# A change to a kernel

A Trainium2 kernel in raw Bass. Each change is traced through the code before it is run; then its result is given, and at the end why.

## The inputs

From the reference program:

~~~python
D_MODEL = 1024
BATCH = 1
SEQ = 256
DEPTH = 2
EPS = 1e-6
ROPE_THETA = 500000.0
Q_BLOCK = 128
D_FF = 2816
NEG_BIG = -1e30
FORCE_SCORE = 1e9
A_HEADS = 6
A_Q_RANK = 192
A_KV_RANK = 128
A_NOPE = 64
A_ROPE = 32
A_V = 64
B_HEADS = 6
B_KV_GROUPS = 2
B_HPG = B_HEADS // B_KV_GROUPS
B_DH = 64
B_ROT = B_DH // 4
CMP_LEN = 32
CMP_STRIDE = 16
SLC_LEN = 64
SLC_TOPN = 16
WINDOW = 512
C_HEADS = 4
C_DH = 32
C_ROT = C_DH // 4
MIX_WIDTH = A_HEADS * A_V + B_HEADS * B_DH + C_HEADS * 2 * C_DH
A_COLS = A_Q_RANK + A_KV_RANK + A_ROPE
B_COLS = B_HEADS * B_DH + 6 * B_KV_GROUPS * B_DH + 3 * B_HEADS
C_COLS = 3 * C_HEADS * 2 * C_DH
IN_COLS = A_COLS + B_COLS + C_COLS
DEPTH_2 = 1
D_MIX = 2 * D_MODEL
D_SSD = D_MIX // 2
D_SC = D_MIX - D_SSD
SSD_HEADDIM = 64
SSD_HEADS = D_SSD // SSD_HEADDIM
SSD_GROUPS = 4
SSD_HPG = SSD_HEADS // SSD_GROUPS
SSD_STATE = 128
SSD_CONV = 4
D_XBC = D_SSD + 2 * SSD_GROUPS * SSD_STATE
CHUNK = 128
SC_GROUPS = 16
SC_CONV = 3
N_META = 16
TOP_K = 2
def setup_inputs(seed=0):
    out = dict(first_inputs(seed))
    for name, value in second_inputs(seed + 1).items():
        if name != "x":
            out[name + "_2"] = value
    return out
def setup_inputs(seed=0):
    import zlib
    import numpy as np
    out = dict(_drawn_inputs(seed))
    spreads = {}
    factors = {'mla_q_norm': 6.252,
     'mla_kv_norm': 6.299,
     'nsa_pe_k': 5.56,
     'diff_sub_norm': 3.485,
     'ssd_conv_b_2': 2.965,
     'ssd_norm_2': 3.706,
     'sc_norm_2': 3.328,
     'norm_ffn_2': 3.145,
     'router_group_b_2': 4.363,
     'router_expert_b_2': 4.185,
     'norm_final_2': 2.833}
    for name, (base, spread) in spreads.items():
        noise = np.random.default_rng([zlib.crc32(name.encode()), seed]).standard_normal(out[name].shape)
        drawn = base * np.exp(spread * noise) if base else spread * noise
        out[name] = jnp.asarray(drawn.astype(out[name].dtype))
    for name, factor in factors.items():
        out[name] = (out[name] * factor).astype(out[name].dtype)
    return out
~~~

## The kernel

This version passes the check below. Parts that the changes do not touch are left out, as marked.

~~~python
from contextlib import ExitStack
import numpy as np
import concourse.bass as bass
from concourse import mybir
F32 = mybir.dt.float32
F32R = mybir.dt.float32r
BF16 = mybir.dt.bfloat16
I32 = mybir.dt.int32
ALU = mybir.AluOpType
ACT = mybir.ActivationFunctionType
AX = mybir.AxisListType.X
P = 128
# ... lines 13 to 106 left out
def build(nc, a, out):
    ctx = ExitStack()
    with ctx:
# ... lines 110 to 323 left out
        stacks_in = [sem(f"stacks_in_{n}") for n in "kv"]
# ... lines 325 to 363 left out
        def late_norm_act(act, i, gain, u=U1, unit=None):
# ... lines 365 to 369 left out
            if unit is not None:
                split_high(act, *unit)
# ... lines 372 to 491 left out
        def mlp_dve(dve, f, i, g, c0, vectors=False):
            def gate(g_, c, bank=G_BANK):
# ... lines 494 to 508 left out
            late_fold(dve, i)
            split_low(dve, g, c0 + 2)
            split_low(dve, g, c0 + 3)
            split_low(dve, g, c0 + 4)
            late_rstd(dve, i)
            gate(g, c0)
            product(g, c0 + 1, 0, first=True)
            low_step(0)
            gate(g, c0 + 2, G_BANK_1)
            split_low(dve, g, c0 + 5)
            product(g, c0 + 3, 1, bank=U_BANK_1)
            split_low(dve, g, c0 + 6)
            low_step(1)
            if vectors:
                dve.wait_ge(start_act, 1)
                dve.tensor_tensor(GG[:, :], GC[:, 48:56], GC[:, 56:64], ALU.mult)
                dve.tensor_tensor(GFE[:, :], GC[:, 48:56], GC[:, 48:56], ALU.mult)
                dve.tensor_copy(GNEXT[:, 0:KT], GC[:, 8:16])
                dve.tensor_tensor(GNEXT[:, KT:2 * KT], GC[:, 48:56], GC[:, 56:64], ALU.mult)
                dve.drain()
                dve.tensor_scalar(GFE[:, :], GFE[:, :], EPS, None, ALU.add)
                dve.wait_ge(consts_in, 32)
                for dst, src in CASTS:
                    dve.tensor_copy(dst[:, :], K[:, src])
            with dve.Fori(2, STEPS - 1) as it:
                split_low(dve, g + it, c0 + 1)
                gate(g + it, c0 - 1)
                split_low(dve, g + it, c0 + 2)
                product(g + it, c0, it)
                split_low(dve, g + it, c0 + 3)
                low_step(it)
            last = STEPS - 1
            split_low(dve, g, c0 + 3 * last + 1)
            gate(g, c0 + 3 * last - 1)
            split_low(dve, g, c0 + MLP_UNITS - 1)
            product(g, c0 + 3 * last, last)
            low_step(last, HH_LAST, HL_LAST)
            split_low(dve, g, c0 + MLP_UNITS)
        def mlp_residual(dve, f, g, c, i=None, gain=None):
            for j in range(4):
                if j < 3:
                    dve.wait_ge(bank_done, 3 * f + (j + 1))
                else:
                    dve.wait_ge(unit_used, used(g, c))
                dve.scalar_tensor_tensor(out=X[:, 2 * j:2 * j + 2, SEQ], in0=two(psum[:, j, :]), scalar=0.5,
                                         in1=X[:, 2 * j:2 * j + 2, SEQ], op0=ALU.mult, op1=ALU.add).then_inc(x_ready, 1)
                if gain is not None and j:
                    late_low(dve, i, j - 1, gain)
            if gain is not None:
                late_low(dve, i, 3, gain)
        SINGLES, PAIRS = 6, range(3, HEADS // 2)
        def pe_pair(p, after_o=(), lead=(), fill=()):
            h = 2 * p
            return [*lead] + ([f"s{h + 2}", f"s{h + 3}"] if lead else []) + [f"t{h}"] \
                + ([f"s{h + 2}", f"s{h + 3}"] if h < HEADS - 2 and not lead else []) + [f"o{h}", *after_o, f"t{h + 1}", *fill, f"o{h + 1}"]
        def act_pair(p, mid=(), late=()):
            h = 2 * p
            return [f"pt{h}"] + ([f"e{h + 2}"] if h < HEADS - 2 else []) + [*mid, f"pt{h + 1}", *late] \
                + ([f"e{h + 3}"] if h < HEADS - 2 else [])
        def dve_pair(p, mid=()):
            h = 2 * p
            return ([f"m{h + 2}", f"m{h + 3}"] if h < HEADS - 2 else []) + [*mid, f"ev{p}"] \
# ... lines 571 to 578 stand in the diff
                                           "s16", "s17", "o12", "t14", "o14", "t15", "o15"]
# ... lines 580 to 594 stand in the diff
                          + dve_pair(11, ("low4",)) + dve_pair(12) + ["low5"])
        pool_marks = Marks(sem("mixer_pool"), ["cos0", "cos1", "qcos", "cos2", "cos3", "cos4"])
        PM, AM, DM, LM = pe_marks, act_marks, dve_marks, pool_marks
        C1 = MLP_UNITS
        C2 = C1 + PROJ_UNITS
        C3 = C2 + OUT_UNITS
        C_A, C_NSA, C_C = 96 ** -0.5, 64 ** -0.5, 32 ** -0.5
        ROTS = [(slice(QB0, QB1 + 1), slice(0, 2), 1), (slice(QB2, KC + 1), slice(2, 4), 1),
                (slice(QC0, QC1 + 1), slice(6, 8), 2), (slice(KC0, KC1 + 1), slice(8, 10), 2),
                (slice(KS, KW + 1), slice(4, 6), 1)]
        ROT_UNIT = (2, 3, 4, 5, 7)
        PROJ_BANK = (0, 1, 0, 1, 0, 1, 0, 1, 0)
        TOKEN_UNITS = (6, 8)
        T_BANK, O_BANK = 6, 7
        ROPE = slice(64, 96)
        OUT_TILES = ((0, 1), (2, 6), (7,), (3,), (4,), (5,))
        OUT_WIDTH = [len(tiles) * D for tiles in OUT_TILES]
        OUT_OF = {k: (u, m) for u, tiles in enumerate(OUT_TILES) for m, k in enumerate(tiles)}
        def sparse_of(h):
            p, m = divmod(h - 14, 2)
            return p % 2, p // 2 + 3 * m
        def head_of(h):
            if h < 6:
                return QA[:, h, :], KA[:, h, :], VA, h * 64, C_A
            if h < 14:
                n, s = divmod(h - 6, 2)
                rows = slice((n % 2) * 64 + s * 32, (n % 2) * 64 + s * 32 + 32)
                return ROT[rows, R_QC + n // 2, :], ROT[rows, R_KC0 + n // 2, :], VB, 256 + n * 64, C_C
            kind, n = sparse_of(h)
            gq, j = divmod(n, 3)
            rows = slice(gq * 64, gq * 64 + 64)
            return ROT[rows, j, :], ROT[rows, R_KS + kind, :], VB, kind * 128 + gq * 64, C_NSA
        def small_loads(sp, l, group):
            if group == 0:
                sp.wait_ge(mixer_free, l + 1)
            one = bass.ds(l, 1)
            with nc.allow_non_contiguous_dma(reason="small vectors"):
                transfers = (
                    (WUQ[:, 0, :], a["mla_w_uq"][bass.ds(l * 192, 128), :]),
                    (WUQ[0:64, 1, :], a["mla_w_uq"][bass.ds(l * 192 + 128, 64), :]),
                    *[(WUKV[:, m * 384:m * 384 + 384].rearrange("p (h f) -> p h f", h=6),
                       a["mla_w_ukv"][bass.ds(l * 128, 128), :].rearrange("p (h m f) -> p m h f", h=6, m=2)[:, m]) for m in range(2)],
                    (PHI1[:, 0, :, :], a["nsa_phi_k1"][bass.ds(l * 2048, 2048), :].rearrange("(a p) e -> p a e", p=P)),
                    (PHI1[:, 1, :, :], a["nsa_phi_v1"][bass.ds(l * 2048, 2048), :].rearrange("(a p) e -> p a e", p=P)),
                    (PHI2[0:64, 0, :], a["nsa_phi_k2"][bass.ds(l * 64, 64), :]),
                    (PHI2[0:64, 1, :], a["nsa_phi_k2"][bass.ds(l * 64, 64), :]),
                    (PHI2[64:128, 0, :], a["nsa_phi_v2"][bass.ds(l * 64, 64), :]),
                    (PE2[:, 0, :], a["nsa_pe_k"][bass.ds(l * 16, 16), :].rearrange("a p -> p a")),
                    (PE2[:, 1, :], a["nsa_pe_v"][bass.ds(l * 16, 16), :].rearrange("a p -> p a")),
                    (GQ[:, 0:1], a["mla_q_norm"][one, 0:128].rearrange("a p -> p a")),
                    (GQ[0:64, 1:2], a["mla_q_norm"][one, 128:192].rearrange("a p -> p a")),
                    (GQ[:, 2:3], a["mla_kv_norm"][one, :].rearrange("a p -> p a")),
                    (LAMV[:, 0, :], a["diff_lq1"][one, :].to_broadcast([P, 32])),
                    (LAMV[:, 1, :], a["diff_lk1"][one, :].to_broadcast([P, 32])),
                    (LAMV[:, 2, :], a["diff_lq2"][one, :].to_broadcast([P, 32])),
                    (LAMV[:, 3, :], a["diff_lk2"][one, :].to_broadcast([P, 32])),
                    (SUBN[:, :], a["diff_sub_norm"][one, :].to_broadcast([P, 64])),
                )
                first, last = ((0, 4), (4, 5), (5, 6), (6, len(transfers)))[group]
                for dst, src in transfers[first:last]:
                    sp.dma_start(dst, src).then_inc(small_in, 16)
        SMALLS = 19
# ... lines 657 to 725 left out
        def mixer_pe(pe, l, g, i):
# ... lines 727 to 751 left out
            def first_half(j, ks=range(KT)):
                unit_ready(pe, g, C1 + j)
                if j - 2 in TOKEN_UNITS:
                    pe.wait_ge(AM.sem, AM.at("vb_c", l))
                elif j >= 2:
                    pe.wait_ge(DM.sem, DM.at(f"p{j - 2}", l))
                half_unit(j, 0, ks)
            def second_half(j, ks=range(KT)):
                half_unit(j, 1, ks).then_inc(unit_used, 1)
            def unit(j):
                first_half(j)
                second_half(j)
# ... lines 764 to 782 left out
            def joined(p):
                h = 2 * p
                pe.wait_ge(DM.sem, DM.at(f"c{p}", l))
                for n in range(3):
                    mm = pe.transpose(psum[:, T_BANK, n * P:n * P + P], PROB[:, h % 4, n * P:n * P + P], K[:, K_ID])
                mm.then_inc(PM.sem, PM.inc(f"t{h}"))
# ... lines 789 to 799 left out
            def next_scores(h):
                pe.wait_ge(DM.sem, DM.at(f"m{h - 1}", l))
                pair_scores(h)
            def head(h, between=lambda: None):
                transposed(h)
                between()
                if h == 4:
                    pe.wait_ge(DM.sem, DM.at("m5", l))
                    pair_scores(6)
                elif h < 4:
                    scores(h + 2)
                values(h)
# ... lines 812 to 848 left out
            second_half(1)
            first_half(2)
# ... lines 851 to 856 left out
                               start=(t == 0), stop=True, skip_group_check=True)
            mm.then_inc(PM.sem, PM.inc("stat"))
            second_half(2)
            unit(3)
            pe.wait_ge(small_in, SMALLS * 16 * (l + 1))
            pe.wait_ge(DM.sem, DM.at("cqn", l))
            for rows, n in ((slice(0, P), 0), (slice(0, 64), 1)):
                for h in range(6):
                    mm = pe.matmul(psum[0:96, 4 + h // 2, (h % 2) * T:(h % 2 + 1) * T], WUQ[rows, n, h * 96:h * 96 + 96],
                                   CQN[rows, n, :], start=(n == 0 and h % 2 == 0), stop=(n == 1), skip_group_check=True)
                    if n and h % 2:
                        mm.then_inc(PM.sem, PM.inc(f"uq{h // 2}"))
            unit(4)
            for j in range(3):
                if j % 2 == 0:
                    pe.wait_ge(AM.sem, AM.at(f"uq{j // 2}", l))
                mm = pe.matmul(psum[:, 4 + j // 2, (j % 2) * T:(j % 2 + 1) * T], WUKV[:, j * P:j * P + P],
                               CQN[:, 2, :], start=(j % 2 == 0), stop=True, skip_group_check=True)
            mm.then_inc(PM.sem, PM.inc("nope"))
            unit(5)
            pe.wait_ge(AM.sem, AM.at("nope", l))
            wv = WUKV[:, 384:768]
            for t in range(2):
                mm = pe.matmul(psum[:, 6 + t, 0:384], CQN[:, 2, t * P:t * P + P], wv, start=True, stop=True)
            mm.then_inc(PM.sem, PM.inc("mla_v"))
            pe.wait_ge(DM.sem, DM.at("ra", l))
            pe.wait_ge(keys_copied, 16 * (l + 1))
            scores(0)
            scores(1)
            pe.wait_ge(DM.sem, DM.at("blocks", l))
            for j in range(16):
                for n in range(2):
                    mm = pe.matmul(psum[n * 64:n * 64 + 64, 3, 0:30], PHI1[:, n, j, :],
                                   BLK[:, n, j, :, :].rearrange("p g c -> p (g c)"), start=(j == 0),
                                   stop=(j == 15), skip_group_check=True)
            mm.then_inc(PM.sem, PM.inc("h1"))
            first_half(6, EARLY)
            pe.wait_ge(AM.sem, AM.at("mla_v", l))
            head(0, lambda: half_unit(6, 0, LATE))
            head(1, lambda: half_unit(6, 1, EARLY))
            pe.wait_ge(DM.sem, DM.at("h1", l))
            pe.matmul(psum[:, 3, 384:414], PHI2[0:64, :, :].rearrange("p n d -> p (n d)"), H1[0:64, :], start=True, stop=True,
                      skip_group_check=True)
            for gq in range(2):
                for j in range(3):
                    mm = pe.matmul(psum[32 * j:32 * j + 15, 3, gq * 192 + j * 64:gq * 192 + j * 64 + 64],
                                   H1[64:128, gq * 15:gq * 15 + 15], PHI2[64:128, 0, :], start=False, stop=True,
                                   skip_group_check=True)
            mm.then_inc(PM.sem, PM.inc("kv_cmp"))
            head(2, lambda: second_half(6, LATE))
            head(3, lambda: first_half(7, EARLY))
            pe.wait_ge(AM.sem, AM.at("kv", l))
            for t in range(2):
                mm = pe.transpose(psum[:, 3, t * P:t * P + P], PROJ[:, CQ1, t * P:t * P + P], K[:, K_ID])
            mm.then_inc(PM.sem, PM.inc("gate_t"))
            head(4, lambda: half_unit(7, 0, LATE))
            pe.wait_ge(AM.sem, AM.at("gate", l))
            for n in range(6):
                for gq in range(2):
                    rows = slice(gq * 64, gq * 64 + 64)
                    mm = pe.matmul(psum[:, 2 + gq, n * 32:n * 32 + 32], ROT[rows, n % 3, n // 3 * P:n // 3 * P + P], KCMP[rows, :],
                                   start=(n == 0), stop=True, skip_group_check=True)
# ... lines 919 to 931 stand in the diff
            pe.wait_ge(DM.sem, DM.at("p7", l))
            tokens_to_features((0, 1), 1).then_inc(PM.sem, PM.inc("ot01"))
            pe.wait_ge(AM.sem, AM.at("t_cmp", l))
            for n in range(4):
                mm = pe.matmul(psum[:, 2 + n // 2, (n % 2) * 192:(n % 2) * 192 + 192], PCT[:, n, :], VBLK[:, n // 2, :],
                               start=(n % 2 == 0), stop=True, skip_group_check=True)
            mm.then_inc(PM.sem, PM.inc("o_cmp"))
            pe.wait_ge(AM.sem, AM.at("vb_b", l))
            tokens_to_features((2,), 0).then_inc(PM.sem, PM.inc("ot2"))
            joined(4)
            next_scores(12)
            values(8)
            out_tile(0, "cmp_out", range(4, KT))
            pe.wait_ge(DM.sem, DM.at("low2", l))
            out_part(0, range(0, 2))
            joined(5)
            pe.wait_ge(DM.sem, DM.at("rot4", l))
            next_scores(14)
            values(10)
            out_part(0, range(2, 4))
            out_part(1, range(0, 4))
            joined(6)
            next_scores(16)
            values(12)
            transposed(14)
            out_part(1, range(4, 6))
            values(14)
            transposed(15)
            out_part(1, range(6, KT))
            out_tile(2, "low2", range(0, 3))
            values(15)
            pair_begin(8)
            pe.wait_ge(DM.sem, DM.at("o_diff", l))
            feature_tile(6)
            transposed(17)
            out_part(2, range(3, KT))
            pe.wait_ge(DM.sem, DM.at("low6", l))
            values(17)
            pair_begin(9)
            feature_tile(7)
            transposed(19)
            out_tile(6, "low6")
            pe.wait_ge(DM.sem, DM.at("low7", l))
            values(19)
            pair_begin(10)
            feature_tile(3)
            transposed(21)
            out_tile(7, "low7")
            pe.wait_ge(DM.sem, DM.at("low3", l))
            values(21)
            pair_begin(11)
            pe.wait_ge(DM.sem, DM.at("tile4", l))
            feature_tile(4)
            transposed(23)
            out_tile(3, "low3")
            pe.wait_ge(DM.sem, DM.at("low4", l))
            values(23)
            pair_begin(12)
            transposed(25)
            unit_ready(pe, g, C2 + 4)
            out_part(4, range(0, 4))
            values(25)
# ... lines 994 to 998 left out
        def mixer_act(act, l, g):
            def high_of(n):
                split_high(act, g, C1 + n, UNIT if n < PROJ_UNITS else OUT_WIDTH[n - PROJ_UNITS] if n < PROJ_UNITS + OUT_UNITS else UNIT)
            def weights(h):
                act.wait_ge(DM.sem, DM.at(f"m{h}", l))
                for t, (c0, c1) in enumerate(((0, P), (P, 3 * P))):
                    ins = act.activation(PROB[:, h % 4, c0:c1], PROB[:, h % 4, c0:c1], ACT.Exp, bias=MX[:, h % 4, t:t + 1],
                                         scale=-1.0, accum_out=SUMS[:, h, t:t + 1])
                ins.then_inc(AM.sem, AM.inc(f"e{h}"))
            def probabilities(h):
                act.wait_ge(PM.sem, PM.at(f"t{h}", l))
                act.activation(PT[:, :], psum[:, T_BANK, 0:384], ACT.Copy).then_inc(AM.sem, AM.inc(f"pt{h}"))
            def token_values(j, mark, col):
                act.wait_ge(unit_used, used(g, C1 + j))
                for t in range(2):
                    ins = act.activation(VB[:, t, col:col + 256], psum[:, PROJ_BANK[j], t * 256:t * 256 + 256], ACT.Copy,
                                         scale=RSC[:, t:t + 1])
                ins.then_inc(AM.sem, AM.inc(mark))
            def head(h):
                probabilities(h)
                if h:
                    weights(h + 1)
            def feature_high(k):
                act.wait_ge(PM.sem, PM.at(f"ot{k}", l))
                act.activation(UH[:, k, :], psum[:, O_BANK, T:2 * T], ACT.Copy).then_inc(AM.sem, AM.inc(f"high{k}"))
            def out_high(mark, ready, k0, n, bank):
                act.wait_ge(PM.sem, PM.at(ready, l))
                act.activation(UH[:, k0:k0 + n, :], psum[:, bank, 0:n * T].rearrange("p (k t) -> p k t", k=n), ACT.Copy)\
                   .then_inc(AM.sem, AM.inc(mark))
            high_of(3)
            act.wait_ge(DM.sem, DM.at("p1", l))
            act.activation(CQN[:, :, :], PROJ[:, 0:3, :], ACT.Square).then_inc(AM.sem, AM.inc("sq"))
            high_of(4)
            act.wait_ge(PM.sem, PM.at("stat", l))
            act.activation(RTMP[:, 0:T], psum[:, 7, 0:T], ACT.Sqrt, scale=1.0 / 192, bias=eps[:, :])
            act.activation(RTMP[:, T:2 * T], psum[:, 7, T:2 * T], ACT.Sqrt, scale=1.0 / 128, bias=eps[:, :])\
               .then_inc(AM.sem, AM.inc("std"))
            high_of(5)
            act.wait_ge(DM.sem, DM.at("lam_in", l))
            act.activation(LAM[:, 2:4], LAM[:, 0:2], ACT.Exp).then_inc(AM.sem, AM.inc("lam"))
            high_of(6)
            for n in range(3):
                act.wait_ge(PM.sem, PM.at(f"uq{n}", l))
                act.activation(QA[:, 2 * n:2 * n + 2, :], two(psum[0:96, 4 + n, :]), ACT.Copy).then_inc(AM.sem, AM.inc(f"uq{n}"))
            high_of(7)
            act.wait_ge(PM.sem, PM.at("nope", l))
            both = psum[:, 4:6, :].rearrange("p b (j t) -> p (b j) t", j=2)
            for m in range(2):
                ins = act.activation(KA[0:64, m:6:2, :], both[m * 64:m * 64 + 64, 0:3, :], ACT.Copy)
            ins.then_inc(AM.sem, AM.inc("nope"))
            act.wait_ge(PM.sem, PM.at("mla_v", l))
            for t in range(2):
                ins = act.activation(VA[:, t, :], psum[:, 6 + t, 0:384], ACT.Copy)
            ins.then_inc(AM.sem, AM.inc("mla_v"))
            weights(0)
            weights(1)
            act.wait_ge(PM.sem, PM.at("h1", l))
            act.activation(H1[:, :], psum[:, 3, 0:30], ACT.Exp, scale=-1.0)\
               .then_inc(AM.sem, AM.inc("h1e"))
            high_of(8)
            head(0)
            head(1)
            act.wait_ge(PM.sem, PM.at("kv_cmp", l))
            for gq in range(2):
                rows = slice(gq * 64, gq * 64 + 64)
                act.activation(KCMP[rows, 0:15], psum[rows, 3, 384 + gq * 15:384 + gq * 15 + 15], ACT.Copy)
            for gq in range(2):
                for j in range(3):
                    ins = act.activation(VBLK[32 * j:32 * j + 15, gq, j * 64:j * 64 + 64],
                                         psum[32 * j:32 * j + 15, 3, gq * 192 + j * 64:gq * 192 + j * 64 + 64], ACT.Copy)
            ins.then_inc(AM.sem, AM.inc("kv"))
            head(2)
            head(3)
            token_values(6, "vb_c", 256)
# ... lines 1073 to 1090 stand in the diff
            weights(10)
            probabilities(8)
            out_high("high2", "ot2", 2, 1, 0)
            weights(11)
            weights(12)
            probabilities(10)
            weights(13)
            high_of(11)
            weights(14)
            probabilities(12)
            weights(15)
            probabilities(14)
            weights(16)
            act.wait_ge(DM.sem, DM.at("sub_sq", l))
            act.activation(DST[:, 8:16], DST[:, 0:8], ACT.Sqrt, scale=1.0 / 64, bias=eps[:, :])\
               .then_inc(AM.sem, AM.inc("sub_std"))
            probabilities(15)
            weights(17)
            probabilities(16)
            high_of(12)
            weights(18)
            feature_high(6)
            probabilities(17)
            weights(19)
            probabilities(18)
            weights(20)
            feature_high(7)
            probabilities(19)
            weights(21)
            probabilities(20)
            high_of(13)
            weights(22)
            feature_high(3)
            probabilities(21)
            weights(23)
            probabilities(22)
            high_of(14)
            weights(24)
            feature_high(4)
            probabilities(23)
            weights(25)
            probabilities(24)
            high_of(15)
            probabilities(25)
            out_high("high5", "ot5", 5, 1, T_BANK)
        def mixer_dve(dve, l, g, i):
            def low_of(n):
                split_low(dve, g, C1 + n, UNIT if n < PROJ_UNITS else OUT_WIDTH[n - PROJ_UNITS] if n < PROJ_UNITS + OUT_UNITS else UNIT)
            def projected(j):
                dve.wait_ge(unit_used, used(g, C1 + j))
                dve.tensor_tensor(PROJ[:, 2 * j:2 * j + 2, :], two(psum[:, PROJ_BANK[j], :]), RSTD2, ALU.mult)\
                   .then_inc(DM.sem, DM.inc(f"p{j}"))
            def rotated(n):
                _, tiles, table = ROTS[n]
                dve.wait_ge(swapped[n], (64 if table == 1 else 128) * (l + 1))
                dve.tensor_tensor(SWAP[n], SWAP[n], SIN[:, table:table + 1, :].to_broadcast([P, 2, T]), ALU.mult)
                dve.drain()
                dve.wait_ge(LM.sem, LM.at(f"cos{n}", l))
                dve.tensor_tensor(ROT[:, tiles, :], ROT[:, tiles, :], SWAP[n], ALU.add).then_inc(DM.sem, DM.inc(f"rot{n}"))
            def maxima(h):
                b = 4 + h % 2
                dve.wait_ge(PM.sem, PM.at(f"s{h}", l))
                dve.tensor_copy(MX[:, h % 4, 2:3], eps[:, :])
                for t, (c0, c1, m0) in enumerate(((0, P, K_MASK.start), (P, 3 * P, K_ZERO.start))):
                    ins = dve.tensor_tensor_reduce(out=PROB[:, h % 4, c0:c1], in0=psum[:, b, c0:c1], in1=K[:, m0:K_MASK.stop],
                                                   scale=-head_of(h)[4], scalar=3e38, op0=ALU.add, op1=ALU.min,
                                                   accum_out=MX[:, h % 4, t:t + 1])
                ins.then_inc(DM.sem, DM.inc(f"m{h}"))
            def weigh(p):
                dve.wait_ge(AM.sem, AM.at(f"e{2 * p + 1}", l))
                dve.reciprocal(SUMS[:, 2 * p:2 * p + 2, :], SUMS[:, 2 * p:2 * p + 2, :])
                dve.drain()
                if p >= 7:
                    kind, n = sparse_of(2 * p)
                    gates = GSIG[:, :, 3 * n + 1 + kind:3 * n + 11 + kind:9].rearrange("p t m -> p m t")
                    dve.tensor_tensor(SUMS[:, 2 * p:2 * p + 2, :], SUMS[:, 2 * p:2 * p + 2, :], gates, ALU.mult)
            def joined(p):
                h, n = 2 * p, p - 3
                dve.wait_ge(AM.sem, AM.at(f"e{h + 1}", l))
                dve.reciprocal(INV[:, n, :, :], SUMS[:, h:h + 2, :])
                dve.drain()
                dve.scalar_tensor_tensor(out=RATIO[:, n, :], in0=SUMS[:, h, :], scalar=LAM[:, 5:6], in1=INV[:, n, 1, :],
                                         op0=ALU.mult, op1=ALU.mult)
                dve.drain()
                for t, (c0, c1) in enumerate(((0, P), (P, 3 * P))):
                    ins = dve.scalar_tensor_tensor(out=PROB[:, h % 4, c0:c1], in0=PROB[:, (h + 1) % 4, c0:c1], scalar=RATIO[:, n, t:t + 1],
                                                   in1=PROB[:, h % 4, c0:c1], op0=ALU.mult, op1=ALU.add)
                ins.then_inc(DM.sem, DM.inc(f"c{p}"))
# ... lines 1179 to 1182 left out
            def evacuate(p):
                values = psum[:, O_BANK, 0:T].rearrange("p (m t d) -> p m t d", m=2, t=2)
                factors = SUMS[:, 2 * p:2 * p + 2, :].unsqueeze(3).to_broadcast([P, 2, 2, 64])
                dve.drain()
                dve.wait_ge(PM.sem, PM.at(f"o{2 * p + 1}", l))
                if p < 3:
                    dve.tensor_tensor(OCAT[:, :, p * P:p * P + P].rearrange("p t (m d) -> p m t d", m=2), values, factors, ALU.mult)\
                       .then_inc(DM.sem, DM.inc(f"ev{p}"))
                    return
                scaled = OTMP[:, :].rearrange("p (m t d) -> p m t d", m=2, t=2)
                dve.tensor_tensor(scaled, values, factors, ALU.mult).then_inc(DM.sem, DM.inc(f"ev{p}"))
                dve.drain()
                _, n = sparse_of(2 * p)
                o = OCAT[:, :, 384 + n * P:384 + n * P + P].rearrange("p t (m d) -> p m t d", m=2)
                ins = dve.tensor_tensor(o, o, scaled, ALU.add)
                if p % 2 == 0:
                    ins.then_inc(DM.sem, DM.inc(f"tile{(p - 8) // 2 + 3}"))
            def head(h):
                if h % 2:
                    weigh(h // 2)
                maxima(h + 2)
                if h % 2:
                    evacuate(h // 2)
            def pair_begin(p):
                weigh(p)
                if 2 * p < HEADS - 2:
                    maxima(2 * p + 2)
                    maxima(2 * p + 3)
# ... lines 1211 to 1219 left out
            low_of(3)
            projected(1)
            low_of(4)
# ... lines 1223 to 1225 left out
            dve.reciprocal(RTMP[:, :], RTMP[:, :])
            dve.drain()
            dve.scalar_tensor_tensor(out=CQN[:, 0, :], in0=PROJ[:, CQ0, :], scalar=GQ[:, 0:1], in1=RTMP[:, 0:T],
                                     op0=ALU.mult, op1=ALU.mult)
            dve.scalar_tensor_tensor(out=CQN[0:64, 1, :], in0=PROJ[0:64, CQ1, :], scalar=GQ[0:64, 1:2],
                                     in1=RTMP[0:64, 0:T], op0=ALU.mult, op1=ALU.mult)
            dve.scalar_tensor_tensor(out=CQN[:, 2, :], in0=PROJ[:, CKV, :], scalar=GQ[:, 2:3], in1=RTMP[:, T:2 * T],
                                     op0=ALU.mult, op1=ALU.mult).then_inc(DM.sem, DM.inc("cqn"))
            dve.drain()
            dve.tensor_tensor(RTMP[:, 0:32], LAMV[:, 0, :], LAMV[:, 1, :], ALU.mult)
            dve.tensor_tensor(RTMP[:, 32:64], LAMV[:, 2, :], LAMV[:, 3, :], ALU.mult)
            dve.drain()
            dve.tensor_reduce(LAM[:, 0:2], RTMP[:, 0:64].rearrange("p (n f) -> p n f", n=2), AX, ALU.add)\
               .then_inc(DM.sem, DM.inc("lam_in"))
            projected(2)
            low_of(5)
            projected(3)
            dve.drain()
            dve.wait_ge(tables, l + 1)
            dve.tensor_tensor(RTMP[ROPE, 0:T], PROJ[ROPE, CQ1, :], COS[ROPE, 0, :], ALU.mult)
            dve.wait_ge(key_swapped, 32 * (l + 1))
            dve.tensor_tensor(RTMP[ROPE, T:2 * T], KX[ROPE, :], SIN[ROPE, 0, :], ALU.mult)
            dve.drain()
            dve.tensor_tensor(KA[ROPE, 0, :], RTMP[ROPE, 0:T], RTMP[ROPE, T:2 * T], ALU.add)\
               .then_inc(DM.sem, DM.inc("kpe"))
            low_of(6)
            rotated(1)
            rotated(0)
            projected(4)
            dve.wait_ge(AM.sem, AM.at("lam", l))
            dve.tensor_tensor(LAM[:, 4:5], LAM[:, 3:4], LAM[:, 2:3], ALU.subtract)
            dve.tensor_scalar(LAM[:, 6:7], K[:, bass.ds(K_LAM.start + LAYERS + l, 1)], 1.0, None, ALU.mult)
            dve.drain()
            dve.tensor_tensor(LAM[:, 5:6], LAM[:, 4:5], K[:, bass.ds(K_LAM.start + l, 1)], ALU.subtract)
            dve.drain()
            dve.wait_ge(query_swapped, 32 * (l + 1))
            dve.tensor_tensor(QX[ROPE], QX[ROPE], SIN[ROPE, 0:1, :].to_broadcast([32, 6, T]), ALU.mult)
            dve.drain()
            dve.wait_ge(LM.sem, LM.at("qcos", l))
            dve.tensor_tensor(QA[ROPE, :, :], QCOS[ROPE, :, :], QX[ROPE], ALU.add).then_inc(DM.sem, DM.inc("ra"))
            for n in range(2):
                dve.wait_ge(stacks_in[n], 64 * (l + 1))
                st = STACK[:, n, :, :].rearrange("p g (c s) -> p s g c", s=16)
                for half in range(2):
                    ins = dve.tensor_tensor(BLK[:, n, 8 * half:8 * half + 8, :, :], st[:, 0:16:2, :, half:half + 15],
                                            PE2[:, n, 8 * half:8 * half + 8].unsqueeze(2).unsqueeze(3).to_broadcast([P, 8, 2, 15]),
                                            ALU.add)
            ins.then_inc(DM.sem, DM.inc("blocks"))
            low_of(7)
            projected(5)
            maxima(0)
            maxima(1)
            rotated(2)
            low_of(8)
            dve.wait_ge(AM.sem, AM.at("h1e", l))
            dve.tensor_scalar(H1[:, :], H1[:, :], 1.0, None, ALU.add).then_inc(DM.sem, DM.inc("h1a"))
            dve.drain()
            dve.reciprocal(H1[:, :], H1[:, :])
            dve.drain()
            dve.tensor_tensor(H1[:, :], H1[:, :], psum[:, 3, 0:30], ALU.mult)\
               .then_inc(DM.sem, DM.inc("h1"))
            head(0)
            head(1)
# ... lines 1289 to 1295 stand in the diff
            dve.reciprocal(GSIG[:, :, :], GSIG[:, :, :])
            cmp_flat = PCMP[:, :, :].rearrange("p n c -> p (n c)")
            dve.wait_ge(PM.sem, PM.at("s_cmp", l))
            dve.scalar_tensor_tensor(out=cmp_flat.rearrange("p (g c) -> p g c", g=2), in0=psum[:, 2:4, 0:192], scalar=C_NSA,
                                     in1=K[:, K_CMP].rearrange("p (g c) -> p g c", g=2), op0=ALU.mult, op1=ALU.add)
            dve.drain()
            dve.tensor_reduce(CSUM[:, :], PCMP[:, :, :], AX, ALU.max)
# ... lines 1303 to 1329 stand in the diff
                                        psum[:, 2 + gq, 0:384].rearrange("p (t j d) -> p t j d", t=2, j=3),
                                        COEF[:, gq * 6:gq * 6 + 6].rearrange("p (t j) -> p t j", t=2).unsqueeze(3).to_broadcast([P, 2, 3, 64]),
                                        ALU.mult)
            ins.then_inc(DM.sem, DM.inc("cmp_out"))
            out_low("low2", "high2", 2, 1, 0)
            maxima(12)
            joined(5)
            maxima(13)
            rotated(4)
            difference(4)
            maxima(14)
            joined(6)
            maxima(15)
            difference(5)
            low_of(11)
            maxima(16)
            weigh(7)
            maxima(17)
            difference(6)
            squares_of = RTMP[:, :].rearrange("p (h t d) -> p h t d", h=4, t=2)
            dve.drain()
            dve.tensor_tensor(squares_of, DIFF[:, :, :, :], DIFF[:, :, :, :], ALU.mult)
            dve.drain()
            dve.tensor_reduce(DST[:, 0:8].rearrange("p (h t) -> p h t", h=4), squares_of, AX, ALU.add)\
               .then_inc(DM.sem, DM.inc("sub_sq"))
            dve.wait_ge(AM.sem, AM.at("sub_std", l))
            dve.reciprocal(DST[:, 16:24], DST[:, 8:16])
            dve.drain()
            dve.tensor_scalar(DST[:, 16:24], DST[:, 16:24], LAM[:, 6:7], None, ALU.mult)
            dve.drain()
            dve.tensor_tensor(DIFF[:, :, :, :], DIFF[:, :, :, :],
                              DST[:, 16:24].rearrange("p (h t) -> p h t", h=4).unsqueeze(3).to_broadcast([P, 4, 2, 64]), ALU.mult)
            dve.drain()
            dve.tensor_tensor(OCAT[:, :, 768:1024].rearrange("p t (h d) -> p h t d", h=4), DIFF[:, :, :, :],
                              SUBN[:, :].unsqueeze(1).unsqueeze(1).to_broadcast([P, 4, 2, 64]), ALU.mult)\
               .then_inc(DM.sem, DM.inc("o_diff"))
            evacuate(7)
            pair_begin(8)
            low_of(12)
            feature_low(6)
            evacuate(8)
            pair_begin(9)
            feature_low(7)
            evacuate(9)
            pair_begin(10)
            low_of(13)
            feature_low(3)
            evacuate(10)
            pair_begin(11)
            low_of(14)
            feature_low(4)
            evacuate(11)
            pair_begin(12)
            low_of(15)
            evacuate(12)
            dve.drain().then_inc(mixer_free, 1)
            out_low("low5", "high5", 5, 1, T_BANK)
            gain = layer_gain(32, l)
            for j in range(4):
                if j < 3:
                    dve.wait_ge(PM.sem, PM.at(f"x{j}", l))
                else:
# ... lines 1392 to 1397 left out
            low_of(16)
# ... lines 1399 to 1433 left out
        EM = Marks(sem("hybrid_dve"), ["m_r", "wdt_l", "rs", "u0", "u1", "rs_t", "ul0", "ul1", "rstd0"]
                   + [x for j in range(8) for x in [f"x{j}"] + (["dt_raw", "dt_abs"] if j == 1 else []) + (["dt_r"] if j == 5 else [])]
                   + ["xdt0", "cums", "h0", "step", "sc0", "state0", "xdt1", "h1", "mt10", "mt11", "mt12", "mt13", "sc1", "scn0", "sc_low0",
# ... lines 1437 to 2231 left out
        def first_loads_sp(sp):
            sp.wait_ge(ssd_over, 1)
            sp.dma_start(GAINL[:, :], a["norm_final_2"].to_broadcast([P, D])).then_inc(gains_in, 16)
            for unit in list(expert_order())[0:5]:
                expert_load(sp, 0, *unit)
        def expert_sp(sp):
            order = list(expert_order())
            def load_some(q, group, units):
                g = G2 + q * (PASS_UNITS // 3)
                for unit in units:
                    sp.wait_ge(unit_low, 3 * g + (EU + unit_of(*unit) - RAWS + 4))
                    expert_load(sp, group, *unit)
# ... lines 2244 to 2293 left out
        def router_dve(dve):
# ... lines 2295 to 2299 left out
            def first_max(values, m, eq, m2, onehot):
# ... lines 2301 to 2306 left out
                dve.tensor_reduce(c(m2), c(eq, eq + 4), AX, ALU.max)
                dve.drain()
                return dve.tensor_tensor(c(onehot, onehot + 4), c(eq, eq + 4), wide(m2), ALU.is_equal)
# ... lines 2310 to 2757 left out
        def _(act):
            start_act_program(act)
            late_norm_act(act, 0, gain(0), unit=(0, 1))
            with act.Fori(0, LAYERS) as l:
# ... lines 2762 to 2771 left out
                late_norm_act(act, 3 * l + 3, next_gain(l), unit=(g, LAYER_UNITS + 1))
# ... lines 2773 to 2843 left out
~~~

## The check

Each version is built for the chip and then run in the instruction-level simulator with its race detector on. The run must end, and the outputs must be finite and agree with the reference within bounds. A version can fail by a data race, a semaphore race, a deadlock, NaN or inf, wrong values, a read of memory that it has not written, or a refusal by the build. The simulator fills memory that was never written with NaN and refuses most reads of bytes that still belong to an earlier tile. The race detector takes semaphore waits and drains, with what follows from them, as order. Queue order serves between TensorE's matmuls and transposes, except in the row-tile case below; on another engine it does not order a compute instruction's write after an earlier compute instruction's read, whatever the distance. It also counts as data races, when nothing orders them, two engines on one PSUM bank and 32-partition quadrant, reads included; two matmuls from different row tiles of one tiling mode into one bank and quadrant; and two Pool instructions in which different Q7 cores both read or both write the same 16 partitions, the cores being counted from each operand's start partition. A wait on an engine's compute instruction covers its earlier compute instructions. Most reads of SBUF or PSUM bytes last written under another tensor's name are refused, padding included.

## Change 1, to the kernel above

~~~diff
--- before.py
+++ after.py
@@ -571,8 +571,8 @@
                 + ([f"tile{(p - 8) // 2 + 3}"] if p in (8, 10, 12) else [])
         pe_marks = Marks(sem("mixer_pe"), ["stat", "uq0", "uq1", "uq2", "nope", "mla_v", "s0", "s1",
                                            "h1", "t0", "s2", "o0", "t1", "s3", "o1", "kv_cmp", "t2", "s4", "o2", "t3", "s5", "o3",
-                                           "gate_t", "t4", "s6", "s7", "o4", "s_cmp", "t5", "o5", "t_cmp",
-                                           "s8", "s9", "t6",
+                                           "gate_t", "t4", "s6", "s7", "o4", "s_cmp", "t5", "o5",
+                                           "s8", "s9", "t_cmp", "t6",
                                            "s10", "s11", "o6", "ot01", "o_cmp", "ot2", "t8",
                                            "s12", "s13", "o8", "t10",
                                            "s14", "s15", "o10", "t12",
@@ -580,15 +580,15 @@
                          + pe_pair(8, ("ot6",)) + pe_pair(9, ("ot7",)) + pe_pair(10, ("ot3",)) + pe_pair(11, ("ot4",)) + pe_pair(12)
                          + ["ot5", "x0", "x1", "x2"])
         act_marks = Marks(sem("mixer_act"), ["sq", "std", "lam", "uq0", "uq1", "uq2", "nope", "mla_v", "e0", "e1", "h1e", "pt0", "pt1", "e2",
-                                             "kv", "pt2", "e3", "pt3", "e4", "vb_c", "gate", "pt4", "e5", "e_cmp", "pt5", "e6", "e7", "t_cmp",
-                                             "e8", "e9", "vb_b", "pt6", "high01", "e10", "pt8", "high2", "e11",
+                                             "kv", "pt2", "e3", "pt3", "e4", "vb_c", "gate", "pt4", "e5", "pt5", "e6", "e_cmp", "e7",
+                                             "e8", "t_cmp", "e9", "vb_b", "pt6", "high01", "e10", "pt8", "high2", "e11",
                                              "e12", "pt10", "e13", "e14", "pt12", "e15", "pt14", "e16", "sub_std", "pt15", "e17"]
                           + act_pair(8, ("high6",)) + act_pair(9, ("high7",)) + act_pair(10, ("high3",))
                           + act_pair(11, ("high4",)) + act_pair(12) + ["high5"])
         dve_marks = Marks(sem("mixer_dve"), ["p0", "p1", "cqn", "lam_in", "p2", "p3", "kpe", "rot1", "rot0", "p4", "ra", "blocks", "p5",
-                                             "m0", "m1", "rot2", "h1a", "h1", "m2", "m3", "ev0", "rot3", "m4", "m5", "ev1", "s_cmp",
-                                             "m6", "p_cmp", "m7", "ev2", "p7",
-                                             "m8", "c3", "m9", "m10", "c4", "m11", "ev3", "low01", "cmp_out", "low2",
+                                             "m0", "m1", "rot2", "h1a", "h1", "m2", "m3", "ev0", "rot3", "m4", "m5", "ev1", "m6", "m7", "s_cmp",
+                                             "ev2", "p_cmp", "p7",
+                                             "c3", "m8", "m9", "c4", "m10", "m11", "ev3", "low01", "cmp_out", "low2",
                                              "m12", "c5", "m13", "rot4", "ev4", "m14", "c6", "m15", "ev5",
                                              "m16", "m17", "ev6", "sub_sq", "o_diff", "ev7"]
                           + dve_pair(8, ("low6",)) + dve_pair(9, ("low7",)) + dve_pair(10, ("low3",))
@@ -919,13 +919,14 @@
             mm.then_inc(PM.sem, PM.inc("s_cmp"))
             head(5, lambda: half_unit(7, 1, EARLY))
             second_half(7, LATE)
+            next_scores(8)
+            first_half(8)
             pe.wait_ge(DM.sem, DM.at("p_cmp", l))
             for n in range(4):
                 mm = pe.transpose(psum[0:96, 2, n * P:n * P + P],
                                   PCMP[:, 3 * n:3 * n + 3, :].rearrange("p j c -> p (j c)"), K[:, K_ID])
             mm.then_inc(PM.sem, PM.inc("t_cmp"))
-            next_scores(8)
-            unit(8)
+            second_half(8)
             joined(3)
             next_scores(10)
             values(6)
@@ -1073,18 +1074,18 @@
             act.wait_ge(PM.sem, PM.at("gate_t", l))
             act.activation(GSIG[:, :, :], psum[:, 3, 0:T].rearrange("p (t f) -> p t f", t=2)[:, :, 96:114], ACT.Exp, scale=-1.0)\
                .then_inc(AM.sem, AM.inc("gate"))
+            head(4)
             high_of(9)
-            head(4)
+            head(5)
             act.wait_ge(DM.sem, DM.at("s_cmp", l))
             act.activation(PCMP[:, :, :], PCMP[:, :, :], ACT.Exp).then_inc(AM.sem, AM.inc("e_cmp"))
-            head(5)
             weights(7)
+            weights(8)
             act.wait_ge(PM.sem, PM.at("t_cmp", l))
             act.activation(PCT[:, :, :], psum[0:96, 2, :].rearrange("p (n q) -> p n q", n=4), ACT.Copy)\
                .then_inc(AM.sem, AM.inc("t_cmp"))
+            weights(9)
             high_of(10)
-            weights(8)
-            weights(9)
             token_values(8, "vb_b", 0)
             probabilities(6)
             out_high("high01", "ot01", 0, 2, 1)
@@ -1289,7 +1290,8 @@
             rotated(3)
             head(2)
             head(3)
-            low_of(9)
+            maxima(6)
+            maxima(7)
             dve.wait_ge(AM.sem, AM.at("gate", l))
             dve.tensor_scalar(GSIG[:, :, :], GSIG[:, :, :], 1.0, None, ALU.add)
             dve.drain()
@@ -1303,27 +1305,29 @@
             dve.drain()
             dve.tensor_tensor(PCMP[:, :, :], PCMP[:, :, :], CSUM[:, :].unsqueeze(2).to_broadcast([P, 12, 32]), ALU.subtract)\
                .then_inc(DM.sem, DM.inc("s_cmp"))
-            head(4)
+            weigh(2)
+            evacuate(2)
+            low_of(9)
             dve.wait_ge(AM.sem, AM.at("e_cmp", l))
             dve.tensor_reduce(CSUM[:, :], PCMP[:, :, :], AX, ALU.add)
             dve.drain()
             dve.tensor_tensor(cmp_flat, cmp_flat, K[:, K_CMP01], ALU.mult).then_inc(DM.sem, DM.inc("p_cmp"))
             dve.reciprocal(CSUM[:, :], CSUM[:, :])
-            head(5)
             projected(7)
+            joined(3)
             maxima(8)
-            joined(3)
             maxima(9)
+            joined(4)
             low_of(10)
             for gq in range(2):
                 c = slice(gq * 6, gq * 6 + 6)
                 dve.tensor_tensor(COEF[:, c].rearrange("p (t j) -> p t j", t=2), CSUM[:, c].rearrange("p (t j) -> p t j", t=2),
                                   GSIG[:, :, gq * 9:gq * 9 + 9:3], ALU.mult)
             maxima(10)
-            joined(4)
             maxima(11)
             difference(3)
             out_low("low01", "high01", 0, 2, 1)
+            dve.drain()
             dve.wait_ge(PM.sem, PM.at("o_cmp", l))
             for gq in range(2):
                 ins = dve.tensor_tensor(OCAT[:, :, 384:768].rearrange("p t (j g d) -> p t j g d", j=3, g=2)[:, :, :, gq, :],
~~~

### Trace

1. Hunks in order.
   - PE marks: `t_cmp` moves from after `o5` to after `s9`.
   - ACT marks: `e_cmp` moves after `e6`, `t_cmp` after `e8`.
   - DVE marks: `m6`, `m7` move before `s_cmp`, `ev2` before `p_cmp`, and `c3` before `m8`; `c4` stays after `m9`, but `m10` now follows it.
   - `mixer_pe`: `next_scores(8)` (banks 4, 5) and `first_half(8)` (bank 0) come before the PCMP transposes (bank 2); `second_half(8)` comes after them.
   - `mixer_act`: `high_of(9)` follows `head(4)`, `head(5)` precedes the PCMP Exp, `weights(8)` precedes the PCT copy, `weights(9)` precedes `high_of(10)`.
   - `mixer_dve`, first part: `maxima(6)`, `maxima(7)` replace `low_of(9)`. Second part: `weigh(2)`, `evacuate(2)`, `low_of(9)` replace `head(4)`; `head(5)` goes; `joined(3)` and `joined(4)` move earlier; a drain is added before the `o_cmp` wait.

2. Does each mark list equal the order in which its engine increments?
   - PE: `head(4)` gives t4, s6, s7, o4; then s_cmp; `head(5)` gives t5, o5; then s8, s9, t_cmp, and `joined(3)` gives t6. The list agrees.
   - ACT: gate, pt4, e5, pt5, e6, e_cmp, e7, e8, t_cmp, e9, vb_b, pt6. It agrees; `high_of` has no mark.
   - DVE: m5, ev1, m6, m7, s_cmp, ev2, p_cmp, p7, c3, m8, m9, c4, m10, m11, ev3. It agrees.
   - The old `head(4)` was `maxima(6)`, and the old `head(5)` was `weigh(2)`, `maxima(7)`, `evacuate(2)`. All four calls are still made once, so no count is lost.

3. Is there a cycle of waits?
   - DVE `maxima(6)` waits s6. PE issues it in `head(4)` after t4 (e4, from the earlier `head(3)` on ACT) and `DM.at("m5")`, already incremented. s7 follows in the same call.
   - DVE then waits gate, which ACT gives after gate_t, before any PE `head(4)` work. DVE waits s_cmp, which needs o4, hence pt4; ACT reaches pt4 straight after gate.
   - ACT: e5 needs m5, pt5 needs t5, e6 needs m6; all are upstream. Then it waits DM s_cmp, and e_cmp follows.
   - DVE `weigh(2)` needs e5; `evacuate(2)` needs o5, which needs pt5, ahead of the s_cmp wait on ACT. `low_of(9)` can need `high_of(9)`, which sits between pt4 and pt5. Then e_cmp, then p_cmp.
   - PE `next_scores(8)` waits m7, done before s_cmp on DVE. `first_half(8)` waits vb_c, which ACT gives before gate. p_cmp needs neither s8 nor unit 8.
   - ACT `weights(8)` needs m8, which follows c3, which needs e7, the previous ACT entry. PE t_cmp does not need e8. ACT `weights(9)` needs m9, and s9 is already issued. DVE `joined(4)` needs e9, and m9 precedes it. The chain runs forward throughout.

4. Unit slots: the insides of `split_low`, `split_high` and `unit_ready` are left out. Can the later `low_of(9)`, or unit 8 split in two, starve a wait?
   - In the earlier order `high_of(9)` and `low_of(9)` came before pt4 and m6, so they cannot need unit 7's completion. They are only later now, and unit 6 completes in PE `head(2)`.
   - `first_half(8)` needs unit 8 halves, from `high_of(8)` and `low_of(8)`, both earlier.
   - `high_of(10)` follows e9. If it waits for unit 8, `second_half(8)` needs only p_cmp, which does not depend on it. `low_of(10)` follows c4 and depends on `high_of(10)`, which needs m9 at most. Nothing closes on itself.

5. PROB and MX slots, `h % 4`: can a maxima write over bytes still in use?
   - `maxima(6)` writes slot 2, read by t2 and e2. s6 comes after t4 on PE, and a wait on s6 covers t2, which followed e2. `maxima(7)`, slot 3, is covered by t3 in the same way.
   - `maxima(8)`, slot 0: s8 is now issued after t5, so t4 is covered. `maxima(9)`, slot 1: t5 precedes s9. `maxima(8)` runs after `joined(3)`, which uses slots 2 and 3 only.
   - `maxima(10)` writes slot 2 and `maxima(11)` slot 3, both used by DVE's own `joined(3)`. DVE queue order does not order a write after a read, but c3 → PE `joined(3)` → t6 → `next_scores(10)` → s10, s11 → DVE waits supply the order.
   - `joined(4)` reads slots 0 and 1 after `AM.at("e9")`, which covers e8. It uses n = 1 of INV and RATIO, so `joined(3)`'s entries are untouched.

6. PSUM banks.
   - Banks 4 and 5: `next_scores(8)` waits `DM.at("m7")`, covering both reads by `maxima(6)` and `maxima(7)`. Heads 8 and 9 use other row strips than 6 and 7, but that wait also separates those matmuls through m6 and m7.
   - Bank 0: `first_half(8)` waits vb_c, the ACT read of unit 6. Transposes in bank 2 between its halves cannot clear bank 0's bits: on the PSUM page of the Trainium skill a first matmul clears only its own 2 KiB bank.
   - Bank 2: s_cmp scores are read by DVE before the s_cmp mark, and the transposes wait for the later p_cmp. ACT reads bank 2 after PM t_cmp, and the o_cmp matmuls wait AM t_cmp. Bank 3 has no new user.
   - Bank 6: t6 waits c3, which waited e7, after pt5 on ACT. t8 needs bank 6 free of pt6; c4 now covers only e9, before pt6. Does PE supply the rest? `values(6)` stands before `joined(4)` on PE and its operand PT comes from pt6; the body of `values` is left out, but its place and `joined(4)`'s wait are unaltered, and e9 preceded pt6 before as well.
   - Bank 7: `evacuate(2)` waits o5. Bank 1: `ot01` waits p7, after the read by `projected(7)`.

7. DVE same-engine hazards, since drains moved. The Trainium skill's VectorE page states that a following instruction may read stale data without a wait.
   - CSUM: the subtract that reads the maximum and the later sum that overwrites it are separated by s_cmp → ACT Exp → `AM.at("e_cmp")`. The sum is drained before the reciprocal. The reciprocal to the COEF read formerly passed the drains of `head(5)`; now the drains in `joined(3)` and `joined(4)` stand between.
   - GSIG: the reciprocal is followed by the drains after the score step before COEF reads it.
   - COEF: the write is followed by maxima(10), maxima(11), `difference(3)`, `out_low`, then the read. `joined(4)`'s drains no longer lie there. `difference(3)` is unprinted, yet the new `dve.drain()` just before the o_cmp wait closes this by itself.
   - SUMS for heads 4 and 5: `weigh(2)` drains, and `evacuate` drains again, before the multiply reads them.
   - INV and RATIO from `joined(3)` are followed by `joined(4)`'s drains before `difference(3)`.

8. OCAT: `ot01` waits p7 and `ot2` comes later. ev2 still precedes p7 in DVE order, so columns 256 to 384 are written. PT: pt5 waits t5, after `values(4)` on PE; pt6 waits t6, after `values(5)`. VB is written by `token_values(8)` after `used(g, C1 + 8)`, now given by `second_half(8)`, so both halves are in. PCT's copy still follows t_cmp.

9. No new operand, shape or tile appears, so build rules and values are unaltered. All arithmetic is the same, in another order across independent buffers. The riskiest new access is the COEF read after `joined(4)` left the gap; `dve.drain()` before `dve.wait_ge(PM.sem, PM.at("o_cmp", l))` closes it. The remaining doubt lies in unprinted helpers. The forecast is a pass.

Verdict before the run: it passes the check (chance of passing: 88 in 100).

### Result

The version passed the check. It also gave the right result on a Trainium2 chip.

## Why change 1 passed

A near version failed with a data race:

~~~text
RaceCondition: Single-core race (core 0)
READ(COEF_81) without proper synchronization with prior op WRITE(COEF_81) which is DVE instruction #254, but this READ is only synchronized with DVE instructions through #250.
Prior Instruction I-9163 : DVE TensorTensor out=[dt.float32@COEF_81_set:[[12, 128], [1, 6]]] in=[dt.float32@CSUM_78_set:[[12, 128], [1, 6]], dt.float32@GSIG_77_set:[[36, 128], [18, 2], [3, 3]]] op=AluOpType.mult 
[cut]
~~~

From that version to this one:

~~~diff
--- before.py
+++ after.py
@@ -1328,4 +1328,5 @@
             difference(3)
             out_low("low01", "high01", 0, 2, 1)
+            dve.drain()
             dve.wait_ge(PM.sem, PM.at("o_cmp", l))
             for gq in range(2):
~~~

The order most easily lost is on DVE, between the `COEF` write and its read. The passing version before the change had `joined(4)` between them, after `maxima(10)`, and its `dve.drain()` lines ordered the two. The change moves `joined(4)` ahead of the write. What follows the write is `maxima(10)`, `maxima(11)`, `difference(3)` and `out_low`. The added `dve.drain()` before `dve.wait_ge(PM.sem, PM.at("o_cmp", l))` restores the order.

The near version differs in that line alone. Its message names the pair: the `COEF` write is DVE instruction #254, while the read is synchronized with DVE only through #250. So in that run neither the o_cmp wait nor `difference(3)`, whose body is not printed, supplied the order.

The deciding rule is on the VectorE page of the Trainium skill: the pipeline flush after each op does not make a same-engine read after a write safe. The check counts explicit drains and waits as order. Whether the near version would give wrong numbers on a chip is not shown; the same page reports that one intervening DVE operation removed the stale read where it was measured, and several stand between here.

The marks agree with the call order on PE, ACT and DVE, and each wait traced is met by an earlier increment.

The trace in hindsight. Step 7 decided it: it found that `joined(4)`'s drains "no longer lie there" and closed the gap with the new drain, the very line whose absence fails the near version. Step 4 rests on the left-out bodies of `split_low`, `split_high` and `unit_ready`. Step 6 leans on the unprinted `values` for bank 6. The pass settles those doubts for the simulator, and the correct chip run shows that the version works there. The near message also shows that the unprinted `difference(3)` did not order the `COEF` pair.

To carry over. When a block holding drains moves on VectorE, list each write and later read on that engine that stood on either side of it, and find a drain or a covering wait that still lies between them.
